# A change to a kernel

A Trainium2 kernel in raw Bass. Each change is traced through the code before it is run; then its result is given, and at the end why.

## The inputs

From the reference program:

~~~python
D_MODEL = 1024
BATCH = 1
SEQ = 128
DEPTH = 2
DEC_BATCH = 1
DEC_SEQ = 512
PAST_LEN = 128
GRID_W = 64
ROPE_THETA = 10000.0
NORM_EPS = 1e-6
Q_BLOCK = 128
NEG_INF = -1e30
DIFF_HEADS = 4
DIFF_QK_DIM = 64
DIFF_V_DIM = 2 * DIFF_QK_DIM
MLA_HEADS = 8
MLA_Q_RANK = 384
MLA_KV_RANK = 256
MLA_NOPE_DIM = 64
MLA_ROPE_DIM = 32
MLA_V_DIM = 64
AB_IN_SIZES = (DIFF_HEADS * 2 * DIFF_QK_DIM, DIFF_HEADS * 2 * DIFF_QK_DIM, DIFF_HEADS * DIFF_V_DIM,
               MLA_Q_RANK, MLA_KV_RANK, MLA_ROPE_DIM)
AB_IN = sum(AB_IN_SIZES)
AB_OUT = DIFF_HEADS * DIFF_V_DIM + MLA_HEADS * MLA_V_DIM
SWA_HEADS = 16
SWA_KV_HEADS = 4
SWA_GROUP = SWA_HEADS // SWA_KV_HEADS
SWA_HEAD_DIM = 64
WINDOW = 128
SWA_OUT = SWA_HEADS * SWA_HEAD_DIM
SWA_IN = SWA_OUT + 2 * SWA_KV_HEADS * SWA_HEAD_DIM
N_EXPERTS = 16
N_GROUPS = 4
EXPERTS_PER_GROUP = N_EXPERTS // N_GROUPS
TOP_K = 2
D_EXPERT = 256
N_AB_LAYERS = (DEPTH + 1) // 2
N_SWA_LAYERS = DEPTH // 2
F32 = jnp.float32
~~~

The reference program's inputs, by name, type and shape:

~~~text
x_prompt: float32 [1, 128, 1024]
x_sample: float32 [1, 512, 1024]
cache_diff_k: float32 [1, 1, 128, 4, 2, 64]
cache_diff_v: float32 [1, 1, 128, 4, 128]
cache_mla_ckv: float32 [1, 1, 128, 256]
cache_mla_krope: float32 [1, 1, 128, 32]
cache_swa_k: float32 [1, 1, 128, 4, 64]
cache_swa_v: float32 [1, 1, 128, 4, 64]
c: float32 [1, 1024]
c_ctx: float32 [1024]
ada_w: float32 [2, 1024, 6144]
ada_b: float32 [2, 6144]
norm1_g: float32 [2, 1024]
norm2_g: float32 [2, 1024]
final_norm_g: float32 [1024]
ab_w_in: float32 [1, 1024, 2208]
diff_lambda: float32 [1, 4, 64]
diff_subln_g: float32 [1, 128]
mla_q_norm_g: float32 [1, 384]
mla_w_qb: float32 [1, 384, 768]
mla_kv_norm_g: float32 [1, 256]
mla_w_kvb: float32 [1, 256, 1024]
ab_w_out: float32 [1, 1024, 1024]
swa_w_in: float32 [1, 1024, 1536]
swa_sink: float32 [1, 16]
swa_w_out: float32 [1, 1024, 1024]
router_w: float32 [1024, 16]
router_bias: float32 [16]
moe_w_gate: float32 [2, 16, 1024, 256]
moe_w_up: float32 [2, 16, 1024, 256]
moe_w_down: float32 [2, 16, 256, 1024]
~~~

## The kernel

This version passes the check below. Parts that the changes do not touch are left out, as marked.

~~~python
import math
from contextlib import ExitStack
import numpy as np
import concourse.bass as bass
from concourse import mybir
F32 = mybir.dt.float32
I32 = mybir.dt.int32
ALU = mybir.AluOpType
ACT = mybir.ActivationFunctionType
AX_X = mybir.AxisListType.X
P = 128
D = 1024
KC = D // P
MT = 5
PROMPT = 4
KT = 6
CACHE_KT, PROMPT_KT = 4, 5
# ... lines 18 to 21 left out
E, F = 16, 256
NG, EPG = 4, 4
NT = (MT * P * 2 + E * (P - 1)) // P
EPS = 1e-6
NEG = -1e30
# ... lines 27 to 32 stand in the diff
    c = np.zeros((P, NCONST), np.float32)
    i = np.arange(P)
    c[:, C_ID:C_ID + P] = np.eye(P)
    c[:, C_TRI:C_TRI + P] = i[:, None] < i[None, :]
    c[:, C_ONE:C_ONE + P] = 1.0
# ... lines 38 to 59 left out
def attention_units(l):
    heads = [("diff", h) for h in range(8)] + [("mla", h) for h in range(8)] if l == 0 else \
        [("swa", h) for h in range(16)]
    units = []
    for p in range(len(heads) // 2):
        for m in range(MT):
            for kind, h in heads[2 * p:2 * p + 2]:
                if m == PROMPT:
                    kts = [PROMPT_KT]
                elif kind == "swa":
                    kts = [t for t in (m - 1, m, m + 1) if 0 <= t < 4] + [CACHE_KT]
                else:
                    kts = [0, 1, 2, 3, CACHE_KT]
                units.append((kind, m, h, kts))
    return units
def pieces(kts):
    out = []
    for j, t in enumerate(kts):
        if out and t == out[-1][1] + out[-1][2] and j % 4:
            out[-1][2] += 1
        else:
            out.append([j * P, t, 1])
    return out
def build(nc, x_prompt, x_sample, cache_diff_k, cache_diff_v, cache_mla_ckv, cache_mla_krope, cache_swa_k,
          cache_swa_v, c_s, c_ctx, ada_w, ada_b, norm1_g, norm2_g, final_norm_g, ab_w_in, diff_lambda,
          diff_subln_g, mla_q_norm_g, mla_w_qb, mla_kv_norm_g, mla_w_kvb, ab_w_out, swa_w_in, swa_sink,
          swa_w_out, router_w, router_bias, moe_w_gate, moe_w_up, moe_w_down, consts,
          y_prompt, y_sample, new_diff_k, new_diff_v, new_mla_ckv, new_mla_krope, new_swa_k, new_swa_v):
    with ExitStack() as ctx:
        def sb(name, shape, dt=F32):
            return ctx.enter_context(nc.sbuf_tensor(name, shape, dt))
# ... lines 91 to 94 left out
        def scratch(name, shape, dt=F32):
            return nc.dram_tensor(name, shape, dt, kind="Internal").ap()
        class Repeated:
            def __init__(self, name, total):
                self.sem, self.total = sem(name), total
            def at(self, l, n):
                return l * self.total + n
        ps = ctx.enter_context(nc.psum_tensor("ps", [P, 8, 512], F32))
        X = sb("x_rows", [P, MT * D])
# ... lines 104 to 110 stand in the diff
            v = region[:, at:at + int(np.prod(dims))]
            names = "abcd"[:len(dims)]
            if len(dims) > 1:
                v = v.rearrange(f"p ({' '.join(names)}) -> p {' '.join(names)}", **dict(zip(names[1:], dims[1:])))
            return v
        ident = cst[:, C_ID:C_ID + P]
# ... lines 117 to 122 left out
        w_in = view(A, 0, KC, AB_IN)
        qaT = view(A, KC * AB_IN, 4, MT * P)
        qbT = view(A, 0, MH, MT * P)
        kbT = view(A, 20 * KB, MH, NKEY)
        vb = view(A, 44 * KB, KT, 512)
        w_swa = view(A, 0, KC, SWA_IN)
        w_swao = view(A, 48 * KB, KC, D)
        ada_ring = [[view(R, i * 16 * KB, KC, 512) for i in range(3)] for R in (B, A)]
# ... lines 131 to 144 left out
        radd = [view(ST, i * P, P) for i in range(2)]
        rmul = [view(ST, (2 + i) * P, P) for i in range(2)]
        arow = [view(ST, (4 + i) * P, P) for i in range(2)]
        acol = [view(ST, (6 + i) * P, 96) for i in range(2)]
        ada_out = [[view(A, KC * AB_IN + i * 512, 512) for i in range(2)], [view(ST, 8 * KB + i * 512, 512) for i in range(2)]]
        junk = view(ST, 4 * KB, D)
        qrow = view(ST, 0, 512)
        krow = view(ST, 2 * KB, 512)
        rtmp = view(ST, 4 * KB, 512)
        rtmp2 = view(ST, 6 * KB, 512)
        qlrow = view(ST, 8 * KB, QL)
        cvrow = view(ST, 8 * KB + QL, CKV + KR)
# ... lines 157 to 165 stand in the diff
        xg = [[view(A, at * KB + i * D, D) for i in range(2)] for at in (72, 16)]
        xgT = [[view(A, at * KB + i * D, KC, P) for i in range(2)] for at in (48, 24)]
        yr = [view(H, i * D, D) for i in range(2)]
        aT = [view(H, 8 * KB + i * 2 * P, 2 * P) for i in range(2)]
        ebuf = [view(H, 10 * KB + i * 2 * P, 2 * P) for i in range(2)]
# ... lines 171 to 188 left out
        cache_k = sb("cache_k_rows", [P, 512])
        cache_c = view(ST, 8 * KB + QL + CKV + KR, CKV + KR)
        sqj = sb("square_out", [P, 384])
        ckv_g = sb("ckv_g", [P, CKV])
        ada_cols = [sb(f"ada_cols{l}", [P, 96]) for l in range(2)]
        cin = sb("cond_in", [P, 2, KC])
        cex = sb("cond_exp", [P, 2, KC])
        csil = sb("cond_silu", [P, 2, KC])
        gcols = sb("gain_cols", [P, 4])
        rw = sb("router_w_sb", [P, KC, E])
        rbias = sb("router_bias_sb", [P, E])
        sink8 = sb("sink8", [P, 16])
        lam = sb("lam", [P, 8])
        ss = sb("sum_squares", [P, 16])
        var = sb("variance", [P, 16])
        rstd = sb("rstd", [P, 16])
        mhalf = sb("minus_half", [P, 16])
        nmx = sb("neg_max", [P, 4])
        mxs = sb("row_max", [P, 4])
        rsum = sb("row_sum", [P, 4])
        rrec = sb("row_rec", [P, 4])
        orow = sb("head_rows", [P, 2, P])
        osq = sb("head_squares", [P, P])
        scores = sb("scores", [P, MT, E])
        wsel = sb("wsel", [P, 4, MT])
        slots = sb("slots", [P, 2, MT], I32)
        eidf = sb("eid_f", [P, NT])
        eidi = sb("eid_i", [P, NT], I32)
        idall = sb("slot_ids", [P, NT], I32)
        idt = [sb(f"slot_ids_now{i}", [P, 1], I32) for i in range(2)]
        ada_rows = scratch("ada_rows", [2, 2, 6 * D])
        h2_dram = scratch("h2_rows", [MT * P, D])
        y_dram = scratch("expert_rows", [NT * P, D])
        ld_cst, ld_c, ld_x, ld_x2, ld_small, ld_mod = (sem(n) for n in ("ld_cst", "ld_c", "ld_x", "ld_x2", "ld_small", "ld_mod"))
        ld_ada = [sem(f"ld_ada{i}") for i in range(3)]
        ld_win, ld_lat, ld_cache, ld_vcache = (sem(n) for n in ("ld_win", "ld_lat", "ld_cache", "ld_vcache"))
# ... lines 225 to 232 stand in the diff
            return sum(len(units[l][b[0]][3]) == 5 for b in blocks[l][:n])
        def due(l, i, what):
            return [(n, b[0]) for n, b in enumerate(blocks[l]) if b[what] == i]
        ld_wout = Repeated("ld_wout", 16)
        ld_gate = Repeated("ld_gate", 32)
# ... lines 238 to 246 left out
        s_s = Repeated("s_scores", UNITS)
        s_nm = Repeated("s_negmax", UNITS)
        s_p = Repeated("s_probs", UNITS)
        s_cmb = sem("s_combined")
        s_t = Repeated("s_probsT", len(blocks[0]))
        s_ta = Repeated("s_pTa", len(blocks[0]))
        s_td = Repeated("s_pTd", wide(0, len(blocks[0])))
        s_o = Repeated("s_pv", len(blocks[0]))
        s_oe = Repeated("s_oevac", len(blocks[0]))
# ... lines 256 to 258 left out
        s_x = Repeated("s_mixT", UNITS // 2)
        s_xe = Repeated("s_mixed", UNITS // 2)
# ... lines 261 to 303 left out
        chain_d = sem("dve_chain")
# ... lines 305 to 309 left out
        scale_of = {"diff": 64 ** -0.5, "mla": MQ ** -0.5, "swa": 64 ** -0.5}
# ... lines 311 to 317 left out
        def q_of(l, u):
            kind, m, h, _ = u
            half = slice((h % 2) * 64, (h % 2) * 64 + 64)
            if kind == "mla":
                return qbT[0:MQ, h, m * P:(m + 1) * P]
            return (qaT if kind == "diff" else qsT)[half, h // 2, m * P:(m + 1) * P]
        def k_of(l, u, kt, n):
            kind, m, h, _ = u
            half = slice((h % 2) * 64, (h % 2) * 64 + 64)
            cols = slice(kt * P, (kt + n) * P)
            if kind == "mla":
                return kbT[0:MQ, h, cols]
            return kaT[half, h // 2, cols] if kind == "diff" else ksT[half, h // 4, cols]
        def v_of(l, u, kt):
            kind, m, h, _ = u
# ... lines 333 to 340 stand in the diff
            return ap.to_broadcast([P, ap.shape[-1]])
        ada_src = ada_w.rearrange("l (p k) n -> l p k n", k=KC)
        kp = "(k p) n -> p k n"
        block = ctx.enter_context(nc.Block())
        @block.sync
        def _(sp):
            sp.dma_start(cin[:, 0, :], c_s.rearrange("a (p k) -> p (a k)", k=KC)).then_inc(ld_c, 16)
            sp.dma_start(cin[:, 1, :], c_ctx.rearrange("(p k) -> p k", k=KC)).then_inc(ld_c, 16)
            def ada_addends(l):
                for q in range(2):
                    sp.dma_start(radd[l][48 * q:48 * q + 48, :], ada_b[l].rearrange("(j p) -> j p", p=P)).then_inc(ld_mod, 16)
                    for j, n, g in ((0, 1, None), (1, 1, norm1_g), (2, 2, None), (4, 1, norm2_g), (5, 1, None)):
                        at = 48 * q + 8 * j
                        src = consts[0:8 * n, C_ONE:C_ONE + P] if g is None else g[l].rearrange("(j p) -> j p", p=P)
                        sp.dma_start(rmul[l][at:at + 8 * n, :], src).then_inc(ld_mod, 16)
            def ada_weights(l, first, end):
                for i in range(12 * l + first, 12 * l + end):
# ... lines 358 to 380 left out
            def load_rows(dst, l, j, s):
                for q in range(2):
                    sp.dma_start(dst[q], row_bc(ada_rows[l, q:q + 1, j * D:(j + 1) * D])).then_inc(s, 16)
# ... lines 384 to 398 left out
            for l in range(2):
                if l == 0:
                    for w, j in enumerate((4, 3)):
                        load_rows([bc[0][:, 2 * w, :], bc[0][:, 2 * w + 1, :]], 0, j, ld_bc.sem)
                    sp.wait_ge(s_s.sem, s_s.at(0, len(units[0])))
                    sp.wait_ge(s_o.sem, s_o.at(0, len(blocks[0])))
# ... lines 405 to 433 left out
                def weights(e, b, down):
                    todo = ((wd[b], moe_w_down),) if down else ((wg[b], moe_w_gate), (wu[b], moe_w_up))
                    for dst, src in todo:
                        sp.dma_start(dst, src[l][bass.ds(e, 1), :, :].rearrange("e (k p) n -> p (e k) n", p=P))\
# ... lines 438 to 471 left out
            for m in range(MT):
                sp.wait_ge(s_fy, m + 1)
                dst = y_prompt.rearrange("a p d -> (a p) d") if m == PROMPT else \
                    y_sample.rearrange("a p d -> (a p) d")[m * P:(m + 1) * P, :]
                sp.dma_start(dst, x_rows[:, m, :]).then_inc(s_fout, 16)
            sp.wait_ge(s_fout, 16 * MT)
        @block.scalar
        def _(act):
            act.wait_ge(ld_c, 32)
            nc.scalar.activation(cex[:], cin[:], ACT.Exp, scale=-1.0).then_inc(s_cexp, 1)
# ... lines 482 to 497 left out
            def norm1_evac(l, m):
                act.wait_ge(s_n1t.sem, s_n1t.at(l, m + 1))
                for k in range(4):
                    ins = nc.scalar.activation(hT[:, k, m * P:(m + 1) * P], ps[:, (m % 2) * 2, k * P:(k + 1) * P],
                                               ACT.Identity, scale=acolumn(l, m, 1, k), bias=acolumn(l, m, 0, k))
                ins.then_inc(s_n1a.sem, 1)
            def first_weighted(l, m):
                act.wait_ge(s_yc[m].sem, s_yc[m].at(l, 32))
                nc.scalar.activation(yc[2 * m], yc[2 * m], ACT.Copy, scale=wsel[:, 0, m:m + 1]).then_inc(s_ya.sem, 1)
            def ada_rows_out(l, first, end):
                for i in range(12 * l + first, 12 * l + end):
# ... lines 509 to 515 left out
                    nc.scalar.activation(ada_out[l][i % 2][0:2, :], ps[0:2, 4 + i % 2, :], ACT.Copy).then_inc(s_adaev, 1)
            ada_rows_out(0, 0, 6)
            act.wait_ge(s_lamp, 1)
            nc.scalar.activation(lam[:, 2:4], lam[:, 0:2], ACT.Exp).then_inc(s_lamx, 1)
# ... lines 520 to 527 left out
            def ab_transposed(m):
                act.wait_ge(s_abt, 4 * m + 2)
                kt = PROMPT_KT if m == PROMPT else m
                nc.scalar.activation(kaT[:, :, kt * P:(kt + 1) * P], ps[:, 1, :].rearrange("p (c t) -> p c t", c=4),
                                     ACT.Copy).then_inc(s_abta, 1)
                act.wait_ge(s_abt, 4 * m + 3)
                for k in range(3):
                    ins = nc.scalar.activation(qlT[:, k, m * P:(m + 1) * P], ps[:, 2, k * P:(k + 1) * P], ACT.Copy,
                                               scale=gcols[:, k:k + 1])
                ins.then_inc(s_abta, 1)
            for m in range(MT):
# ... lines 539 to 552 left out
                nc.scalar.activation(qlrow, ps[:, 4 + n % 4, 0:QL], ACT.Copy, scale=rstd[:, 8:9]).then_inc(s_aba, 1)
                nc.scalar.activation(cvrow[:, 0:CKV], ps[:, 4 + (n + 1) % 4, 0:CKV], ACT.Copy, scale=rstd[:, 9:10])
                nc.scalar.activation(cvrow[:, CKV:], ps[:, 4 + (n + 1) % 4, CKV:CKV + KR], ACT.Copy).then_inc(s_aba, 1)
                act.wait_ge(s_abp, n + 5)
                kt = PROMPT_KT if m == PROMPT else m
                nc.scalar.activation(vd[:, kt, :], ps[:, 4 + (n + 4) % 4, :], ACT.Copy).then_inc(s_aba, 1)
            ab_transposed(MT - 1)
            act.wait_ge(s_abt, 4 * MT + 1)
            nc.scalar.activation(kaT[:, :, CACHE_KT * P:(CACHE_KT + 1) * P], ps[:, 1, :].rearrange("p (c t) -> p c t", c=4),
                                 ACT.Copy).then_inc(s_abta, 1)
            act.wait_ge(s_about, 64)
            act.wait_ge(s_abt, 4 * MT + 2)
            def qb_transposed(m):
                act.wait_ge(s_qbt, 2 * m + 2)
                nc.scalar.activation(qbT[0:MQ, 4:8, m * P:(m + 1) * P],
                                     ps[0:MQ, (m % 2) * 2 + 1, :].rearrange("p (c t) -> p c t", c=4), ACT.Copy)\
                    .then_inc(s_qbta, 1)
            for j in range(2 * MT):
                m, half = divmod(j, 2)
                if m >= 2 and half == 0:
                    act.wait_ge(s_qbt, 2 * (m - 1))
                act.wait_ge(s_qbp, j + 1)
                nc.scalar.activation(qbrow[m % 2][:, half * 384:(half + 1) * 384], ps[:, 4 + j % 4, 0:384], ACT.Copy)\
                    .then_inc(s_qba, 1)
                if half and m:
                    qb_transposed(m - 1)
            qb_transposed(MT - 1)
            for kt in range(KT):
                act.wait_ge(s_kvp, 2 * kt + 1)
                nc.scalar.activation(vb[:, kt, :], ps[:, 4 + (2 * kt) % 4, :], ACT.Copy).then_inc(s_kva, 1)
            def attention(l):
                U = units[l]
                n = len(U)
                for i in range(n + 5):
                    if i < n:
# ... lines 588 to 608 stand in the diff
                        kind, m, h, _ = U[2 * j]
                        chunk = h // 2 + (4 if kind == "mla" else 0)
# ... lines 611 to 619 stand in the diff
                    if m < MT:
                        act.wait_ge(s_xup.sem, s_xup.at(l, m + 1))
                        if m:
                            act.wait_ge(s_n2ss.sem, s_n2ss.at(l, m))
                        nc.scalar.activation(junk, x_rows[:, m, :], ACT.Square, accum_out=ss[:, m:m + 1])\
                            .then_inc(s_n2ss.sem, 1)
                    if 2 <= m <= MT + 1:
                        act.wait_ge(s_n2t.sem, s_n2t.at(l, m - 1))
                        nc.scalar.activation(xgT[l][m % 2][:, 0:4, :],
                                             ps[:, 4, :].rearrange("p (c t) -> p c t", c=4), ACT.Copy)\
                            .then_inc(s_n2a.sem, 1)
                    if m >= 3:
                        act.wait_ge(s_rt.sem, s_rt.at(l, m - 2))
                        nc.scalar.activation(scores[:, m - 3, :], ps[:, 6, 0:E], ACT.Exp, scale=-1.0)\
                            .then_inc(s_rx.sem, 1)
            def experts(l):
                def gathered(i, b):
                    t = 2 * i + b
                    act.wait_ge(s_mt[l], t + 1)
                    nc.scalar.activation(xgT[l][b][:, 0:4, :], ps[:, 0, :].rearrange("p (c t) -> p c t", c=4),
                                         ACT.Copy).then_inc(s_xea[l], 1)
                def silu(i, b):
                    t = 2 * i + b
                    act.wait_ge(s_gu[l], t + 1)
                    nc.scalar.activation(ebuf[b], ps[:, 2 + b, 0:2 * P], ACT.Exp, scale=-1.0).then_inc(s_ex[l], 1)
                def out_rows(i, b):
                    act.wait_ge(s_dn[l], 2 * i + b + 1)
                    act.wait_ge(s_yw[l][b], 16 * i + 16)
                    nc.scalar.activation(yr[b][:, 0:512], ps[:, 4 + 2 * b, :], ACT.Copy).then_inc(s_yea[l], 1)
# ... lines 649 to 668 left out
            act.wait_ge(s_t.sem, s_t.at(0, len(blocks[0])))
            act.wait_ge(s_o.sem, s_o.at(0, len(blocks[0])))
# ... lines 671 to 681 left out
            def sw_transposed(m, kt):
                if kt != CACHE_KT:
                    act.wait_ge(s_swt, 3 * m + 1)
                    nc.scalar.activation(qsT[:, 0:4, m * P:(m + 1) * P], ps[:, 0, :].rearrange("p (c t) -> p c t", c=4),
                                         ACT.Copy).then_inc(s_swta, 1)
# ... lines 687 to 689 left out
                nc.scalar.activation(ksT[:, :, kt * P:(kt + 1) * P], ps[:, 2, :].rearrange("p (c t) -> p c t", c=4),
                                     ACT.Copy).then_inc(s_swta, 1)
# ... lines 692 to 697 left out
            act.wait_ge(s_t.sem, s_t.at(1, len(blocks[1])))
            act.wait_ge(s_o.sem, s_o.at(1, len(blocks[1])))
# ... lines 700 to 763 left out
        def _(dve):
# ... lines 765 to 771 left out
            ts = nc.vector.tensor_scalar
# ... lines 773 to 784 left out
            link(ts(lam[:, 5:6], gcols[:, 3:4], 1.0 - LAMBDA_INIT, None, ALU.mult))
            link(ts(sink8[:], sink8[:], 8.0, None, ALU.mult))
            def variance(at, n, width, *, out):
                ts(var[:, at:at + n], ss[:, at:at + n], 1.0 / width, EPS, ALU.mult, ALU.add).then_inc(out, 1)
# ... lines 789 to 791 left out
            def ada(l):
# ... lines 793 to 797 left out
                link(nc.vector.scalar_tensor_tensor(out=arow[l][0:96, :], in0=ps[0:96, 2 + l, 0:P],
                                                    scalar=cst[0:96, C_SCL:C_SCL + 1], in1=radd[l][0:96, :],
                                                    op0=ALU.add, op1=ALU.add))
# ... lines 801 to 803 left out
            def normed(l, m):
# ... lines 805 to 807 left out
                ts(xn[l][m % 2], x_rows[:, m, :], rstd[:, m:m + 1], None, ALU.mult).then_inc(s_xn.sem, 1)
            def norm1_evac(l, m):
                dve.wait_ge(s_n1t.sem, s_n1t.at(l, m + 1))
                for k in range(4, KC):
                    ins = ts(hT[:, k, m * P:(m + 1) * P], ps[:, (m % 2) * 2 + 1, (k - 4) * P:(k - 3) * P],
                             acolumn(l, m, 1, k), acolumn(l, m, 0, k), ALU.mult, ALU.add)
# ... lines 814 to 821 left out
            def rope(dst, src, m, dim, heads, done=None):
# ... lines 823 to 831 left out
                return tt(dst, t, t2, ALU.add)
# ... lines 833 to 836 left out
            def latents_transposed(kt, n):
                dve.wait_ge(s_abt, n)
                nc.vector.tensor_copy(ckvT[:, :, kt * P:(kt + 1) * P], ps[:, 3, 0:2 * P].rearrange("p (c t) -> p c t", c=2))
                nc.vector.tensor_copy(krT[0:KR, kt * P:(kt + 1) * P], ps[0:KR, 3, 2 * P:3 * P]).then_inc(s_abtd, 2 if n % 4 == 0 else 1)
            for m in range(MT):
                n = 5 * m
                dve.wait_ge(s_abss, 2 * m + 2)
                ts(var[:, 8:9], ss[:, 8:9], 1.0 / QL, EPS, ALU.mult, ALU.add)
                ts(var[:, 9:10], ss[:, 9:10], 1.0 / CKV, EPS, ALU.mult, ALU.add).then_inc(s_abvar, 1)
# ... lines 846 to 893 left out
            def attention(l):
                U = units[l]
                n = len(U)
                def rows_out(b, u):
                    kind, m, h, _ = U[u]
                    j = u // 2
                    col = slice(u % 4, u % 4 + 1)
                    dve.wait_ge(s_o.sem, s_o.at(l, b + 1))
# ... lines 902 to 908 stand in the diff
                                                            scale=1.0, scalar=0.0, op0=ALU.mult, op1=ALU.add,
                                                            accum_out=ss[:, 12 + j % 2:13 + j % 2]))
                        variance(12 + j % 2, 1, P, out=s_ovar.sem)
# ... lines 912 to 918 stand in the diff
                                dve.wait_ge(s_or.sem, s_or.at(l, j))
                            dve.sem_inc(s_or.sem, 1)
                for i in range(n + 3):
                    if 0 < i < n and i % 2 == 0 and U[i - 1][0] == "diff":
                        w = len(U[i - 1][3]) * P
                        first, second = (slice(u % 4, u % 4 + 1) for u in (i - 2, i - 1))
                        dve.wait_ge(s_p.sem, s_p.at(l, i))
                        link(nc.vector.reciprocal(rrec[:, first], rsum[:, first]),
# ... lines 927 to 939 stand in the diff
                                for j, kt in enumerate(kts[:-1]):
                                    if kt != m:
                                        s = sc[:, j * P:(j + 1) * P]
                                        todo.append(tt(s, s, masks[kt - m], ALU.add))
                            todo.append(nc.vector.tensor_copy(sc[:, w:w + 1], sink8[:, h:h + 1]))
                            link(*todo)
                            w += 1
                        link(nc.vector.tensor_reduce(mxs[:, i % 4:i % 4 + 1], sc[:, 0:w], AX_X, ALU.max))
                        ts(nmx[:, i % 4:i % 4 + 1], mxs[:, i % 4:i % 4 + 1], -scale_of[kind], None, ALU.mult)\
                            .then_inc(s_nm.sem, 1)
                    if i >= 5 and i % 2 and U[i - 5][0] == "diff":
                        j = (i - 5) // 2
# ... lines 952 to 965 stand in the diff
                if l == 0:
                    dve.wait_ge(ld_x2, 32)
                dve.wait_ge(ld_bc.sem, ld_bc.at(l, 64))
                for m in range(MT + 2):
                    if m < MT:
                        for half in range(2):
                            j = 2 * m + half
                            cols = slice(half * 512, half * 512 + 512)
                            dve.wait_ge(s_op.sem, s_op.at(l, j + 1))
                            t = (prow_a, prow_b)[half]
                            tt(t, ps[:, j % 4, :], gate[cond(m)][:, cols], ALU.mult).then_inc(s_oped.sem, 1)
                            dve.wait_ge(s_oped.sem, s_oped.at(l, j + 1))
                            ins = tt(x_rows[:, m, cols], x_rows[:, m, cols], t, ALU.add)
                        ins.then_inc(s_xup.sem, 1)
                    if 1 <= m <= MT:
# ... lines 981 to 990 left out
                        tt(h2, h2, bc[l][:, 2 + cond(u), :], ALU.add).then_inc(s_h2.sem, 1)
# ... lines 992 to 1004 left out
            def route(l):
                sc4 = scores[:].rearrange("p m (g e) -> p m g e", g=NG)
                dve.wait_ge(s_rx.sem, s_rx.at(l, MT))
                link(ts(scores[:], scores[:], 1.0, None, ALU.add))
                link(nc.vector.reciprocal(scores[:], scores[:]))
                link(tt(sel.rearrange("p m g e -> p m (g e)"), scores[:], rbias[:].unsqueeze(1).broadcast_to([P, MT, E]), ALU.add))
                s20 = sel.rearrange("p m g e -> p (m g) e")
                link(tt(pairs[:, :, 0:3], s20[:, :, 0:3], s20[:, :, 1:4], ALU.add),
                     tt(pairs[:, :, 3:5], s20[:, :, 0:2], s20[:, :, 2:4], ALU.add),
                     tt(pairs[:, :, 5:6], s20[:, :, 0:1], s20[:, :, 3:4], ALU.add))
# ... lines 1015 to 1017 left out
                link(nc.vector.tensor_reduce(ing, prod.rearrange("p m g e -> p m e g"), AX_X, ALU.add))
                first_of(ing, oh1)
                link(nc.vector.scalar_tensor_tensor(out=ing2, in0=oh1, scalar=NEG, in1=ing, op0=ALU.mult, op1=ALU.add))
# ... lines 1021 to 1024 left out
                tt(mask, o1, o2, ALU.add).then_inc(s_mask.sem, 1)
                for w, o in ((0, o1), (1, o2)):
                    link(tt(prod, sc4, o, ALU.mult))
                    link(nc.vector.tensor_reduce(wsel[:, w, :], prod.rearrange("p m g e -> p m (g e)"), AX_X, ALU.add))
                link(tt(wsel[:, 2, :], wsel[:, 0, :], wsel[:, 1, :], ALU.add))
# ... lines 1030 to 1037 left out
                for m in range(1, MT):
                    link(tt(pref[:, m, :], pref[:, m - 1, :], tot[:, m - 1, :], ALU.add))
                link(tt(cnt, pref[:, MT - 1, :], tot[:, MT - 1, :], ALU.add))
                link(tt(cum, cum, pref, ALU.add))
                link(tt(thr_hit, cnt.unsqueeze(2).broadcast_to([P, E, MT]),
                        cst[:, C_THR:C_THR + 80].rearrange("p (e k) -> p e k", e=E), ALU.is_gt))
                link(nc.vector.tensor_reduce(ntile, thr_hit, AX_X, ALU.add))
                link(tt(le_hit, ntile.unsqueeze(1).broadcast_to([P, E, E]),
                        cst[:, C_LE:C_LE + E * E].rearrange("p (e k) -> p e k", e=E), ALU.mult))
                link(nc.vector.tensor_reduce(ends, le_hit, AX_X, ALU.add))
                link(tt(hit, ends.unsqueeze(1).broadcast_to([P, NT, E]),
                        cst[:, C_IOTA:C_IOTA + NT * E].rearrange("p (t e) -> p t e", e=E), ALU.is_le))
                link(nc.vector.tensor_reduce(eidf[:], hit, AX_X, ALU.add))
                link(ts(eidf[:], eidf[:], float(E - 1), None, ALU.min))
                nc.vector.tensor_copy(eidi[:], eidf[:]).then_inc(s_slots.sem, 1)
                link(tt(starts, ends, ntile, ALU.subtract))
                link(ts(starts, starts, float(P), None, ALU.mult))
                link(tt(slot, cum, starts.unsqueeze(1).broadcast_to([P, MT, E]), ALU.add))
                for w, o in ((0, o1), (1, o2)):
                    link(tt(prod.rearrange("p m g e -> p m (g e)"), slot, o.rearrange("p m g e -> p m (g e)"), ALU.mult))
                    link(nc.vector.tensor_reduce(slotf[:, w * MT:(w + 1) * MT], prod.rearrange("p m g e -> p m (g e)"),
                                                 AX_X, ALU.add))
                link(nc.vector.tensor_copy(slots[:].rearrange("p w m -> p (w m)"), slotf),
                     ts(slotd, slotf, 1.0 / P, None, ALU.mult))
                tiles = cst[:, C_IOTA:C_IOTA + NT * E:E].unsqueeze(1).broadcast_to([P, 2 * MT, NT])
                link(tt(slot_ge, slotd.unsqueeze(2).broadcast_to([P, 2 * MT, NT]), tiles, ALU.is_ge))
                link(nc.vector.tensor_reduce(slotn, slot_ge, AX_X, ALU.add),
                     tt(slot_hi[:, :, 0:NT - 1], slot_ge[:, :, 0:NT - 1], slot_ge[:, :, 1:NT], ALU.subtract),
                     nc.vector.tensor_copy(slot_hi[:, :, NT - 1:NT], slot_ge[:, :, NT - 1:NT]))
                link(nc.vector.scalar_tensor_tensor(out=slotn, in0=slotn, scalar=-float(P), in1=slotf, op0=ALU.mult, op1=ALU.add))
# ... lines 1068 to 1074 left out
            def experts(l):
# ... lines 1076 to 1080 left out
                def silu(i, b):
                    t = 2 * i + b
                    dve.wait_ge(s_ex[l], t + 1)
                    ts(ebuf[b], ebuf[b], 1.0, None, ALU.add).then_inc(s_mc[l], 1)
# ... lines 1085 to 1111 left out
            def combine(l, m):
# ... lines 1113 to 1117 left out
                tt(x_rows[:, m, :], x_rows[:, m, :], a, ALU.add).then_inc(s_comb[l], 1)
# ... lines 1119 to 1141 left out
            for m in range(MT):
                for o in range(3):
# ... lines 1144 to 1159 left out
                    kt = PROMPT_KT if m == PROMPT else m
# ... lines 1161 to 1188 left out
        def _(pe):
            mm = nc.tensor.matmul
# ... lines 1191 to 1210 left out
            def ada_finish(l):
                pe.wait_ge(s_adac, l + 1)
                nc.tensor.transpose(ps[0:96, 2 + l, 0:P], acol[l], ident).then_inc(s_adat, 1)
                pe.wait_ge(s_adar, l + 1)
                nc.tensor.transpose(ps[:, 4 + l, 0:96], arow[l][0:96, :], ident[0:96, 0:96]).then_inc(s_adat2, 1)
                pe.wait_ge(s_adacol, l + 1)
            def norm1(l):
                for m in range(MT):
# ... lines 1219 to 1222 left out
                    for k in range(KC):
                        ins = nc.tensor.transpose(ps[:, (m % 2) * 2 + k // 4, (k % 4) * P:(k % 4 + 1) * P],
                                                  xn[l][m % 2][:, k * P:(k + 1) * P], ident)
# ... lines 1226 to 1240 left out
            def ab_transposes(m, q, k, ql, cv):
# ... lines 1242 to 1244 left out
                for bank, row, n in ((0, q, 4), (1, k, 4), (2, ql, 3)):
                    if row is None:
                        continue
                    for c in range(n):
                        ins = nc.tensor.transpose(ps[:, bank, c * P:(c + 1) * P], row[:, c * P:(c + 1) * P], ident)
                    ins.then_inc(s_abt, 1)
                for c in range(2):
                    nc.tensor.transpose(ps[:, 3, c * P:(c + 1) * P], cv[:, c * P:(c + 1) * P], ident)
                nc.tensor.transpose(ps[0:KR, 3, 2 * P:3 * P], cv[:, CKV:CKV + KR], ident).then_inc(s_abt, 1)
# ... lines 1254 to 1256 left out
            for m in range(MT):
                for o, grp in enumerate(AB_ORDER):
# ... lines 1259 to 1261 left out
                    for k in range(KC):
                        ins = mm(ps[:, 4 + n % 4, 0:w], hT[:, k, m * P:(m + 1) * P], w_in[:, k, at:at + w],
# ... lines 1264 to 1276 left out
            def qb_transposes(m):
# ... lines 1278 to 1281 left out
                for h in range(MH):
                    ins = nc.tensor.transpose(ps[0:MQ, (m % 2) * 2 + h // 4, (h % 4) * P:(h % 4 + 1) * P],
                                              qbrow[m % 2][:, h * MQ:(h + 1) * MQ], ident)
                    if h % 4 == 3:
                        ins.then_inc(s_qbt, 1)
            for m in range(MT + 1):
                if m < MT:
                    for half in range(2):
                        j = 2 * m + half
                        if j >= 4:
                            pe.wait_ge(s_qba, j - 3)
                        for k in range(3):
                            ins = mm(ps[:, 4 + j % 4, 0:384], qlT[:, k, m * P:(m + 1) * P],
                                     wqb[:, k, half * 384:(half + 1) * 384], start=(k == 0), stop=(k == 2))
# ... lines 1296 to 1299 left out
            for n in range(14):
# ... lines 1301 to 1307 left out
                for k in range(2):
                    if is_v:
                        kt = n // 2
                        ins = mm(ps[:, 4 + n % 4, :], ckvT[:, k, kt * P:(kt + 1) * P], wkvb[:, k, 512:1024],
                                 start=(k == 0), stop=(k == 1))
                    else:
# ... lines 1314 to 1316 left out
                        ins = mm(ps[:, 4 + n % 4, 0:w], wkvb[:, k, p * P:(p + 1) * P], ckvT[:, k, cols],
# ... lines 1318 to 1326 left out
            def attention(l):
                U = units[l]
                n = len(U)
                def times_values(b, u):
                    pe.wait_ge(s_ta.sem, s_ta.at(l, b + 1))
                    if wide(l, b + 1):
                        pe.wait_ge(s_td.sem, s_td.at(l, wide(l, b + 1)))
                    if b:
# ... lines 1335 to 1355 stand in the diff
                        else:
# ... lines 1357 to 1376 stand in the diff
                for m in range(MT + 3):
                    if m < MT:
                        for half in range(2):
                            j = 2 * m + half
                            if j >= 4:
                                pe.wait_ge(s_oped.sem, s_oped.at(l, j - 3))
                            for k in range(KC):
                                ins = mm(ps[:, j % 4, :], hT[:, k, m * P:(m + 1) * P],
                                         w_out[:, k, half * 512:(half + 1) * 512], start=(k == 0), stop=(k == KC - 1))
                            ins.then_inc(s_op.sem, 1)
                    if 2 <= m <= MT + 1:
# ... lines 1388 to 1392 left out
                        for k in range(KC):
                            ins = nc.tensor.transpose(ps[:, 4 + k // 4, (k % 4) * P:(k % 4 + 1) * P],
                                                      xg[l][u % 2][:, k * P:(k + 1) * P], ident)
                        ins.then_inc(s_n2t.sem, 1)
                    if m >= 3:
# ... lines 1398 to 1402 left out
                        for k in range(KC):
                            ins = mm(ps[:, 6, 0:E], xgT[l][u % 2][:, k, :], rw[:, k, :], start=(k == 0), stop=(k == KC - 1))
# ... lines 1405 to 1407 left out
                mm(ps[:, 7, 0:80], tri, m80, start=True, stop=True)
                mm(ps[:, 7, 80:160], ones, m80, start=True, stop=True).then_inc(s_cnt.sem, 1)
# ... lines 1410 to 1412 left out
                for j in range(2 * MT):
                    ins = mm(ps[:, 3, 0:NT], slot_lo[:, j, :], slot_hi[:, j, :], start=(j == 0), stop=(j == 2 * MT - 1))
# ... lines 1415 to 1420 left out
            def experts(l):
                def gathered(i, b):
# ... lines 1423 to 1427 left out
                    for k in range(KC):
                        ins = nc.tensor.transpose(ps[:, k // 4, (k % 4) * P:(k % 4 + 1) * P],
                                                  xg[l][b][:, k * P:(k + 1) * P], ident)
                    ins.then_inc(s_mt[l], 1)
                def gate_up(i, b):
# ... lines 1433 to 1436 left out
                    for q, w in enumerate((wg[b], wg[b], wu[b], wu[b])):
                        for k in range(KC):
                            ins = mm(ps[:, 2 + b, q * P:(q + 1) * P], w[:, k, (q % 2) * P:(q % 2 + 1) * P],
                                     xgT[l][b][:, k, :], start=(k == 0), stop=(k == KC - 1))
                    ins.then_inc(s_gu[l], 1)
                def down(i, b):
# ... lines 1443 to 1447 left out
                    for half in range(2):
                        for q in range(2):
                            ins = mm(ps[:, 4 + 2 * b + half, :], aT[b][:, q * P:(q + 1) * P],
                                     wd[b][:, q, half * 512:(half + 1) * 512], start=(q == 0), stop=(q == 1))
# ... lines 1452 to 1472 left out
            def sw_transposes(m, q, k):
# ... lines 1474 to 1476 left out
                if q is not None:
                    for c in range(KC):
                        ins = nc.tensor.transpose(ps[:, c // 4, (c % 4) * P:(c % 4 + 1) * P], q[:, c * P:(c + 1) * P], ident)
                        if c % 4 == 3:
                            ins.then_inc(s_swt, 1)
                for c in range(4):
                    ins = nc.tensor.transpose(ps[:, 2, c * P:(c + 1) * P], k[:, c * P:(c + 1) * P], ident)
# ... lines 1484 to 1486 left out
            for m in range(MT):
                for o in range(3):
# ... lines 1489 to 1491 left out
                    for k in range(KC):
                        ins = mm(ps[:, 4 + n % 4, :], hT[:, k, m * P:(m + 1) * P], w_swa[:, k, o * 512:(o + 1) * 512],
# ... lines 1494 to 1531 left out
~~~

## The check

Each version is built for the chip and then run in the instruction-level simulator with its race detector on. The run must end, and the outputs must be finite and agree with the reference within bounds. A version can fail by a data race, a semaphore race, a deadlock, NaN or inf, wrong values, a read of memory that it has not written, or a refusal by the build. The simulator fills memory that was never written with NaN and refuses most reads of bytes that still belong to an earlier tile.

## Change 1, to the kernel above

~~~diff
--- before.py
+++ after.py
@@ -27,6 +27,7 @@
 LAMBDA_INIT = 0.8 - 0.6 * math.exp(-0.3 * 0)
 SWA_IN = 1536
 KB = 256
+SW = MT * P
 (C_ID, C_TRI, C_ONE, C_M1, C_M2, C_C64, C_S64, C_C32, C_S32, C_THR, C_IOTA, C_LE, C_CODE, C_TOK, C_SCL,
  C_LO, NCONST) = np.cumsum([0, P, P, P, P, P, 256, 256, P, P, 80, NT * E, E * E, 4, MT, 1, P]).tolist()
 def constants():
@@ -104,7 +105,7 @@
         H = sb("region_h", [P, 20 * KB])
         A = sb("region_a", [P, 80 * KB])
         B = sb("region_b", [P, 48 * KB])
-        ST = sb("region_st", [P, 12 * KB])
+        ST = sb("region_st", [P, 25 * KB // 2])
         G = sb("region_g", [P, 8 * KB])
         cst = sb("cst", [P, NCONST])
         def view(region, at, *dims):
@@ -157,9 +158,8 @@
         qbrow = [view(ST, 0, 768), view(ST, 8 * KB, 768)]
         qsrow = view(ST, 0, D)
         ksrow = view(ST, 8 * KB, 4, 2, 64)
-        prow = [view(ST, i * 644, 644) for i in range(2)]
-        prow_diff = prow + [view(A, 56 * KB + i * 644, 644) for i in range(2)]
-        pT = [view(ST, 1288 + i * 640, MT, P) for i in range(2)]
+        prow = [view(ST, i * SW, SW) for i in range(3)]
+        pT = [view(ST, 3 * SW + i * SW, MT, P) for i in range(2)]
         gate = [view(G, i * D, D) for i in range(2)]
         xn = [gate, [view(ST, 0, D), view(ST, 8 * KB, D)]]
         bc = [view(A, at * KB, 4, D) for at in (56, 0)]
@@ -225,8 +225,10 @@
         units = [attention_units(l) for l in range(2)]
         UNITS = len(units[0])
         assert UNITS == len(units[1])
-        blocks = [[(u, u + 2, u + 3, u + 5) if kind == "diff" else (u, u + 1, u + 2, u + 4 if u % 2 else None)
+        blocks = [[(u, u + 2, u + 3, u + 5 if u % 2 else None)
                    for u, (kind, *_) in enumerate(units[l]) if kind != "diff" or u % 2] for l in range(2)]
+        def blocks_of(l, n):
+            return sum(b[0] < n for b in blocks[l])
         def block_of(l, u):
             return [b[0] for b in blocks[l]].index(u)
         def wide(l, n):
@@ -333,8 +335,10 @@
             if kind == "diff":
                 return vd[:, kt, (h // 2) * P:(h // 2 + 1) * P]
             return vb[:, kt, h * 64:(h + 1) * 64] if kind == "mla" else vs[:, kt, (h // 4) * 64:(h // 4 + 1) * 64]
-        def probs(l, u):
-            return prow_diff[u % 4] if units[l][u][0] == "diff" else prow[u % 2]
+        def score_row(u, w):
+            return ps[:, 2 * (u % 3):2 * (u % 3) + 2, :].rearrange("p a b -> p (a b)")[:, 0:w]
+        def probs_t(u, j):
+            return ps[:, 6, j * P:(j + 1) * P] if j < 4 else ps[:, 2 * (u % 3) + 1, P:2 * P]
         def v_width(u):
             return P if u[0] == "diff" else 64
         def row_bc(ap):
@@ -588,21 +592,21 @@
                         kind, m, h, kts = U[i]
                         w = len(kts) * P + (kind == "swa")
                         act.wait_ge(s_nm.sem, s_nm.at(l, i + 1))
-                        if i >= 2:
-                            u = i - 4 if U[i - 2][0] == "diff" else i - 2
-                            if u >= 0 and U[u][0] == "diff" and u % 2 == 0:
+                        if i >= 3:
+                            u = i - 3
+                            if U[u][0] == "diff" and u % 2 == 0:
                                 act.wait_ge(s_cmb, u // 2 + 1)
-                            elif u >= 0:
+                            else:
                                 act.wait_ge(s_t.sem, s_t.at(l, block_of(l, u) + 1))
-                        sc = ps[:, 2 * (i % 2):2 * (i % 2) + 2, :].rearrange("p a b -> p (a b)")[:, 0:w]
-                        nc.scalar.activation(probs(l, i)[:, 0:w], sc, ACT.Exp, bias=nmx[:, i % 4:i % 4 + 1],
+                        sc = score_row(i, w)
+                        nc.scalar.activation(prow[i % 3][:, 0:w], sc, ACT.Exp, bias=nmx[:, i % 4:i % 4 + 1],
                                              scale=scale_of[kind], accum_out=rsum[:, i % 4:i % 4 + 1])\
                             .then_inc(s_p.sem, 1)
                     for b, u in due(l, i, 1):
                         w = min(len(U[u][3]), 4)
                         act.wait_ge(s_t.sem, s_t.at(l, b + 1))
                         nc.scalar.activation(pT[b % 2][:, 0:w, :],
-                                             ps[:, 4, 0:w * P].rearrange("p (c t) -> p c t", c=w), ACT.Copy)\
+                                             ps[:, 6, 0:w * P].rearrange("p (c t) -> p c t", c=w), ACT.Copy)\
                             .then_inc(s_ta.sem, 1)
                     for _, u in due(l, i, 3):
                         j = u // 2
@@ -611,9 +615,9 @@
                         act.wait_ge(s_x.sem, s_x.at(l, j + 1))
                         dst = hT[:, chunk, m * P:(m + 1) * P]
                         if kind == "diff":
-                            ins = nc.scalar.activation(dst, ps[:, 7, 0:P], ACT.Copy, scale=lam[:, 5:6])
+                            ins = nc.scalar.activation(dst, ps[:, 6, 0:P], ACT.Copy, scale=lam[:, 5:6])
                         else:
-                            ins = nc.scalar.activation(dst, ps[:, 7, 0:P], ACT.Copy)
+                            ins = nc.scalar.activation(dst, ps[:, 6, 0:P], ACT.Copy)
                         ins.then_inc(s_xe.sem, 1)
             def norm2(l):
                 for m in range(MT + 3):
@@ -902,7 +906,7 @@
                     if j >= 2 and (kind == "diff" or u % 2 == 0):
                         dve.wait_ge(s_x.sem, s_x.at(l, j - 1))
                     if kind == "diff":
-                        ts(orow[:, j % 2, :], ps[:, 6, 0:P], rrec[:, (u - 1) % 4:(u - 1) % 4 + 1], None, ALU.mult)\
+                        ts(orow[:, j % 2, :], ps[:, 7, 0:P], rrec[:, (u - 1) % 4:(u - 1) % 4 + 1], None, ALU.mult)\
                             .then_inc(s_oe.sem, 1)
                         dve.wait_ge(s_oe.sem, s_oe.at(l, b + 1))
                         link(nc.vector.tensor_tensor_reduce(out=osq[:], in0=orow[:, j % 2, :], in1=orow[:, j % 2, :],
@@ -912,7 +916,7 @@
                     else:
                         link(nc.vector.reciprocal(rrec[:, col], rsum[:, col]))
                         half = slice((u % 2) * 64, (u % 2) * 64 + 64)
-                        ts(orow[:, j % 2, half], ps[:, 6, 0:64], rrec[:, col], None, ALU.mult).then_inc(s_oe.sem, 1)
+                        ts(orow[:, j % 2, half], ps[:, 7, 0:64], rrec[:, col], None, ALU.mult).then_inc(s_oe.sem, 1)
                         if u % 2:
                             dve.wait_ge(s_oe.sem, s_oe.at(l, b + 1))
                             if l or j:
@@ -927,13 +931,13 @@
                              nc.vector.reciprocal(rrec[:, second], rsum[:, second]))
                         link(nc.vector.scalar_tensor_tensor(out=rrec[:, second], in0=rsum[:, first], scalar=lam[:, 4:5],
                                                             in1=rrec[:, second], op0=ALU.mult, op1=ALU.mult))
-                        nc.vector.scalar_tensor_tensor(out=probs(l, i - 1)[:, 0:w], in0=probs(l, i - 1)[:, 0:w],
-                                                       scalar=rrec[:, second], in1=probs(l, i - 2)[:, 0:w], op0=ALU.mult, op1=ALU.add).then_inc(s_cmb, 1)
+                        nc.vector.scalar_tensor_tensor(out=prow[(i - 1) % 3][:, 0:w], in0=prow[(i - 1) % 3][:, 0:w],
+                                                       scalar=rrec[:, second], in1=prow[(i - 2) % 3][:, 0:w], op0=ALU.mult, op1=ALU.add).then_inc(s_cmb, 1)
                     if i < n:
                         kind, m, h, kts = U[i]
                         w = len(kts) * P
                         dve.wait_ge(s_s.sem, s_s.at(l, i + 1))
-                        sc = ps[:, 2 * (i % 2):2 * (i % 2) + 2, :].rearrange("p a b -> p (a b)")
+                        sc = score_row(i, SW)
                         if kind == "swa":
                             todo = []
                             if m != PROMPT:
@@ -952,14 +956,11 @@
                         dve.wait_ge(s_orstd.sem, s_orstd.at(l, j + 1))
                         ts(orow[:, j % 2, :], orow[:, j % 2, :], rstd[:, 12 + j % 2:13 + j % 2], None, ALU.mult)\
                             .then_inc(s_or.sem, 1)
-                    products = due(l, i, 2)
-                    for b, u in products[:-1]:
-                        rows_out(b, u)
                     for b, u in due(l, i, 1):
                         if len(U[u][3]) == 5:
                             dve.wait_ge(s_t.sem, s_t.at(l, b + 1))
-                            nc.vector.tensor_copy(pT[b % 2][:, 4, :], ps[:, 5, 0:P]).then_inc(s_td.sem, 1)
-                    for b, u in products[-1:]:
+                            nc.vector.tensor_copy(pT[b % 2][:, 4, :], probs_t(u, 4)).then_inc(s_td.sem, 1)
+                    for b, u in due(l, i, 2):
                         rows_out(b, u)
             def out_and_norm2(l):
                 dve.wait_ge(ld_gate.sem, ld_gate.at(l, 32))
@@ -1335,21 +1336,20 @@
                         pe.wait_ge(s_oe.sem, s_oe.at(l, b))
                     kts = U[u][3]
                     for j, kt in enumerate(kts):
-                        ins = mm(ps[:, 6, 0:v_width(U[u])], pT[b % 2][:, j, :], v_of(l, U[u], kt),
+                        ins = mm(ps[:, 7, 0:v_width(U[u])], pT[b % 2][:, j, :], v_of(l, U[u], kt),
                                  start=(j == 0), stop=(j == len(kts) - 1))
                     ins.then_inc(s_o.sem, 1)
                 for i in range(n + 5):
                     if i < n:
                         u = U[i]
-                        if i >= 2:
-                            pe.wait_ge(s_p.sem, s_p.at(l, i - 1))
+                        if i >= 3:
+                            pe.wait_ge(s_p.sem, s_p.at(l, i - 2))
+                            if wide(l, blocks_of(l, i - 2)):
+                                pe.wait_ge(s_td.sem, s_td.at(l, wide(l, blocks_of(l, i - 2))))
                         for col, kt, w in pieces(u[3]):
-                            ins = mm(ps[:, 2 * (i % 2) + col // 512, col % 512:col % 512 + w * P], q_of(l, u),
+                            ins = mm(score_row(i, SW)[:, col:col + w * P], q_of(l, u),
                                      k_of(l, u, kt, w), start=True, stop=True)
                         ins.then_inc(s_s.sem, 1)
-                    products = due(l, i, 2)
-                    for b, u in products[:-1]:
-                        times_values(b, u)
                     for b, u in due(l, i, 1):
                         if U[u][0] == "diff":
                             pe.wait_ge(s_cmb, u // 2 + 1)
@@ -1357,20 +1357,21 @@
                             pe.wait_ge(s_p.sem, s_p.at(l, u + 1))
                         if b:
                             pe.wait_ge(s_ta.sem, s_ta.at(l, b))
-                            if wide(l, b):
-                                pe.wait_ge(s_td.sem, s_td.at(l, wide(l, b)))
+                            pairs_before = sum(x[3] is not None and x[3] < i for x in blocks[l])
+                            if pairs_before:
+                                pe.wait_ge(s_xe.sem, s_xe.at(l, pairs_before))
                         for j in range(len(U[u][3])):
-                            ins = nc.tensor.transpose(ps[:, 4 + j // 4, (j % 4) * P:(j % 4 + 1) * P],
-                                                      probs(l, u)[:, j * P:(j + 1) * P], ident)
+                            ins = nc.tensor.transpose(probs_t(u, j), prow[u % 3][:, j * P:(j + 1) * P], ident)
                         ins.then_inc(s_t.sem, 1)
-                    for b, u in products[-1:]:
+                    for b, u in due(l, i, 2):
                         times_values(b, u)
                     for _, u in due(l, i, 3):
                         j = u // 2
                         pe.wait_ge(s_or.sem, s_or.at(l, j + 1))
+                        pe.wait_ge(s_ta.sem, s_ta.at(l, sum(x[1] <= i for x in blocks[l])))
                         if j:
                             pe.wait_ge(s_xe.sem, s_xe.at(l, j))
-                        nc.tensor.transpose(ps[:, 7, 0:P], orow[:, j % 2, :], ident).then_inc(s_x.sem, 1)
+                        nc.tensor.transpose(ps[:, 6, 0:P], orow[:, j % 2, :], ident).then_inc(s_x.sem, 1)
             def out_and_router(l, w_out):
                 pe.wait_ge(s_xe.sem, s_xe.at(l, len(units[l]) // 2))
                 pe.wait_ge(ld_wout.sem, ld_wout.at(l, 16))
~~~

### Trace

1. Hunks in order.
- `SW = MT * P` = 640.
- `ST` grows from 12*KB to `25 * KB // 2` = 3200 floats.
- `prow` becomes three slots of 640; `prow_diff` goes; `pT` starts at 1920.
- `blocks` becomes (u, u+2, u+3, u+5 for odd u) for every kind; `blocks_of` is added.
- `probs` goes; `score_row` uses banks 2*(u%3), +1; `probs_t` uses bank 6, or columns 128:256 of bank 2*(u%3)+1.
- ACT: waits refer to i-3; Exp writes `prow[i % 3]`; the `pT` copy reads bank 6.
- ACT: the mix copy reads bank 6.
- DVE: `rows_out` reads bank 7 (two hunks).
- DVE: the combine uses `prow[..%3]`; `sc = score_row(i, SW)`.
- DVE: the fifth `pT` copy reads `probs_t(u, 4)`; `products` split removed.
- PE: PV goes to bank 7; scores wait `s_p` i-2 and `s_td`.
- PE: transposes wait `s_xe` instead of `s_td`; the mix transpose goes to bank 6 with a new `s_ta` wait.

2. Space. `pT[1]` ends at 1920 + 1280 = 3200, equal to the size of `ST`. Growth is 128 floats, 512 bytes per partition; the total cannot be formed from the printed lines. Score banks 0 to 5, bank 6 and bank 7 all exist.

3. Shapes: does every slice of `prow` and `sc` fit 640? On ACT, `w = len(kts) * P + (kind == "swa")`. Diff and mla units have at most 5 tiles: w = 640, fits. Swa units: m=0 gives kts [0,1,4], 3 tiles; m=1 gives [0,1,2,4], 4 tiles, w = 513; m=3 gives [2,3,4]; the prompt gives w = 129. The largest is 513, below 640. On DVE `sc[:, w:w + 1]` with w ≤ 512 lies inside the 640 columns. Column 512 is bank+1 column 0, written by the sink copy under `ps` before the max. `probs_t(u, 4)` occurs only with 5 tiles, so never in layer 1.

4. Score matmuls. `pieces([0,1,2,3,4])` gives [0,0,4] and [512,4,1]: columns 0:512 and 512:640, each within one bank. For swa m=1, [0,0,3] and [384,4,1] end at 512. No matmul output crosses a bank. The operand is a slice of a rearranged PSUM view, contiguous along the partition.

5. Score bank reuse. Unit i writes the banks of unit i-3. Readers of them: the DVE mask adds of swa units and the DVE max (before `s_nm`, which ACT waits on before Exp), ACT Exp of i-3 (`s_p` i-2 reached), and the DVE copy of `probs_t(i-3, 4)`. `blocks_of(l, i - 2)` counts blocks with u ≤ i-3; `wide` counts the five-tile ones, so the copy of i-3 is covered. That copy follows the transpose due at PE trip (i-3)+2 = i-1, already issued, and runs at DVE trip i-1, needing only `s_s` i. No cycle.

6. Fifth transpose into bank 2*(u%3)+1. Is Exp of u done reading that bank? For mla `pe.wait_ge(s_p.sem, s_p.at(l, u + 1))` says so. For diff `s_cmb` u//2+1 is raised at DVE trip i=u+1, after `dve.wait_ge(s_p.sem, s_p.at(l, i))`, which covers Exp of u. The DVE read follows `s_t` b+1. The bank has one engine at a time.

7. `prow` reuse. Exp of i overwrites the slot of i-3. Even diff u: its reader is the combine, waited by `s_cmb`. Otherwise the reader is the transpose, waited by `s_t` at `block_of + 1`. Layer 0 has 40 diff units (0 to 39), then 40 mla. i=3: `s_cmb` 1, raised at DVE trip 2, which needs `s_s` 2 and `s_p` 2 only. i=4: u=1, `s_t` 1 at PE trip 3, needing `s_cmb` 1. i=41: u=38, `s_cmb` 20, raised at DVE trip 40, where `U[39]` is diff and 40 < 80. i=42: u=39 has a block. i=43: u=40 is mla, has a block. Nothing waits on a value never reached.

8. Bank 6, three users. Transposes of block b wait `s_ta` b, so ACT finished copying block b-1. They also wait `s_xe` for pairs with x[3] < i; mix copies sit at ACT trip x[3], earlier. The mix transpose at trip i waits `s_ta` for every block with x[1] ≤ i, including the one transposed this trip, whose ACT copy is in ACT trip i ahead of the mix copy and waits only `s_t`. It also waits `s_xe` j. For b=0 of layer 1 the `if b:` guard skips both waits, but `out_and_router` waits `s_xe` for all pairs first. ACT reads follow `s_t` and `s_x`. The Trainium skill, "PSUM — Partial Sum Buffer", asks for guarding by bank; each PE write here follows the last ACT read.

9. Mix timing. Diff u=1: PV at PE trip 4, `rows_out` at DVE trip 4, normalise at DVE trip 6 (the condition `i >= 5 and i % 2` gives i=5 for `U[0]`, so j=0 at trip 5, correcting the 6), mix at PE trip 6. Diff timing is unchanged. Mla odd u: `rows_out` at DVE trip u+3, mix at u+5. DVE runs n+3 = 83 trips, last index 82; the last block u=79 has x[2] = 82, included. Mix at 84 fits `range(n + 5)` on PE and ACT. At the boundary: u=39 `rows_out` at 42, j=19 normalised at trip 43 (`U[38]`), u=40 `rows_out` at 43, u=41 at 44 with `s_or` wait j=20, met by trip 43. `due` now returns at most one block per trip.

10. `orow` reuse. `rows_out` for even u waits `s_x` j-1, pair j-2, whose odd unit is u-3, mixed at PE trip u+2. `rows_out` is at DVE trip u+3. That mix needs `s_or` from DVE trip u, or u+1 where that pair is diff. No cycle.

11. `pT` and the removed `s_td` wait. It guarded bank 5, no longer used for every block's fifth tile. `pT[b % 2]` is overwritten after `s_t` b+1; its reader is PV of b-2, at PE trip u+1 at the latest, issued before the transposes of b at trip u+2. The Trainium skill, "TensorE: Matmul & The Clock Gate", states that matmuls complete in program order, so `s_t` covers it. `times_values` keeps its `s_ta` and `s_td` waits for `pT`, and its `s_oe` wait for bank 7.

12. Four-slot statistics. Mla `rows_out` reads `rsum[u % 4]` at DVE trip u+3; Exp of u+4 rewrites it after `s_nm` u+5, raised at DVE trip u+4, later on the DVE queue, and the reciprocal is passed to `link`, whose body is left out. `rsum[u]` is visible through `s_o`, which follows `s_p` u+1 via PE. Diff `rrec[(u-1) % 4]` is read at trip u+3 and rewritten at trip u+4+... the combine of pair u+3, u+4 runs at trip u+5, later. For mla u=40, `rrec[0]` is written at trip 43; diff u=39 read `rrec[2]`. No clash.

13. Other users of the regions. `pT[1]` now covers 2560:3200 of `ST`, over `qlrow`, `cvrow`, `cache_c`, `ada_out[1]` (2048:3072) and `xn[1][1]`. The old `pT[1]` ran 1928:2568, and so touched `ada_out[1][1]` and `cvrow`; `cache_c` (from 2720 if QL=384) is newly covered. Its readers precede the key projections that the scores consume. The lines that start attention and schedule `ada_rows_out(1, ...)` are left out. Banks 4 and 5 are now first written by scores of unit 2 at PE trip 2 in layer 0 (in layer 1 those scores reach bank 4 only), bank 6 at trip 2 or 3; the entry waits are left out as well. After attention, `out_and_router` waits for the last `s_xe`, which follows all attention PSUM reads.

14. Weighing. No printed line yields a fault: shapes fit, counts are reached, and every PSUM bank changes hands through a semaphore. The riskiest new access is the mix transpose into bank 6, closed by `pe.wait_ge(s_ta.sem, s_ta.at(l, sum(x[1] <= i for x in blocks[l])))` and, in return, by the `pairs_before` wait on `s_xe`. The remaining exposure is SBUF space and the omitted entry waits. The version is expected to pass.

Verdict before the run: it passes the check (chance of passing: 77 in 100).

### Result

The version passed the check.

## Why change 1 passed

A near version failed with a data race:

~~~text
PsumBankConflict: PSUM bank conflict (core 0): PE WRITE(ps) and the earlier DVE READ(ps) both use PSUM bank 1, partitions 0-31, and nothing orders them: the earlier instruction is DVE instruction #163 and engine PE is only synchronized with DVE instructions through #162.
Prior Instruction I-2591 : DVE TensorReduce wait:S[s_scores]>=1 out=[dt.float32@row_max_set:[[4, 128], [1, 1]]] in=[dt.float32@ps_set:[[4096, 128], [1, 640]]] op=AluOpType.max axis=AxisListType.X  update:S[dve_chain]++1
[cut]
~~~

From that version to this one (the hunks that bear on the fault; 10 others are left out):

~~~diff
--- before.py
+++ after.py
@@ -335,5 +337,7 @@
             return vb[:, kt, h * 64:(h + 1) * 64] if kind == "mla" else vs[:, kt, (h // 4) * 64:(h // 4 + 1) * 64]
         def score_row(u, w):
-            return ps[:, 0:4, :].rearrange("p a b -> p (a b)")[:, (u % 3) * SW:(u % 3) * SW + w]
+            return ps[:, 2 * (u % 3):2 * (u % 3) + 2, :].rearrange("p a b -> p (a b)")[:, 0:w]
+        def probs_t(u, j):
+            return ps[:, 6, j * P:(j + 1) * P] if j < 4 else ps[:, 2 * (u % 3) + 1, P:2 * P]
         def v_width(u):
             return P if u[0] == "diff" else 64
@@ -1341,7 +1345,7 @@
                         if i >= 3:
                             pe.wait_ge(s_p.sem, s_p.at(l, i - 2))
-                        if i:
-                            pe.wait_ge(s_s.sem, s_s.at(l, i))
-                        for col, kt, w in pieces(u[3], (i % 3) * MT):
+                            if wide(l, blocks_of(l, i - 2)):
+                                pe.wait_ge(s_td.sem, s_td.at(l, wide(l, blocks_of(l, i - 2))))
+                        for col, kt, w in pieces(u[3]):
                             ins = mm(score_row(i, SW)[:, col:col + w * P], q_of(l, u),
                                      k_of(l, u, kt, w), start=True, stop=True)
~~~

The tightest point is the third score row. A five-tile row is `SW` = 640 columns, more than one 512-column bank. `score_row` gives each row two whole banks, `2 * (u % 3)` and the next, so consecutive units share no bank. A bank pair returns to PE's score matmuls three units later. That reuse waits on `pe.wait_ge(s_p.sem, s_p.at(l, i - 2))`, the Exp of unit i-3, which itself follows the DVE max through `s_nm`. It also waits on `s_td`, for the copy out of `probs_t(u, 4)`.

The near version packed three rows into `ps[:, 0:4, :]` at `(u % 3) * SW`. Unit 0 held columns 0:640 and unit 1 held 640:1280, so both used bank 1 (512:1024). Before unit 1, PE waited only on its own `s_s`. The message names I-2591, a max over 640 columns after `s_scores>=1`, which is unit 0's reduce. The PE write is likely unit 1's first score matmul, at columns 640:1024.

The bytes are disjoint, but the rule goes by bank. The message and the Trainium skill, "PSUM — Partial Sum Buffer", agree: two engines in one bank and quadrant collide even at different addresses. This version on a chip: not run.

The trace in hindsight. Step 5 decided it, with steps 6 and 8 for the other shared banks. Step 14 named bank 6 as riskiest; the near run failed on the score banks instead.

Step 13 is false in "`pT[1]` now covers 2560:3200 of `ST`, over `qlrow`": with QL = 384, `qlrow` spans 2048:2432, under `pT[0]` (1920:2560). Step 5 is false in "needing only `s_s` i": that copy also waits on `s_t`, and on `s_orstd` in odd diff trips from 5.

Step 12 rested on the left-out `link` body; step 13 on left-out entry waits and an unprinted QL. The pass settles SBUF space, and the entry ordering for the simulator only.

To carry over. When a change adds a slot to a ring of PSUM rows wider than 512 columns, map each slot to banks rather than columns. Then check that every PE write into a bank is ordered after the last ScalarE or VectorE access to any part of that bank in the same quadrant.
